# A change to a kernel

A Trainium2 kernel in raw Bass. Each change is traced through the code before it is run; then its result is given, and at the end why.

## The inputs

From the reference program:

~~~python
D_MODEL = 1024
BATCH = 1
SEQ = 1024
DEPTH = 1
SSM_WIDTH = D_MODEL // 2
SSM_GROUP = 16
SSM_GROUPS = SSM_WIDTH // SSM_GROUP
SSM_STATE = 64
SSM_CHUNK_MAX = 512
DT_MIN = 1e-3
DT_MAX = 1e-1
ATTN_HEADS = 8
HEAD_DIM = 64
ATTN_WIDTH = ATTN_HEADS * HEAD_DIM
IDX_HEADS = 8
IDX_DIM = 64
IDX_SCALE = (IDX_HEADS * IDX_DIM) ** -0.5
TOPK_MAX = 256
Q_BLOCK = 128
RMS_EPS = 1e-6
IN_WIDTHS = (
    SSM_WIDTH,
    SSM_WIDTH,
    ATTN_WIDTH,
    HEAD_DIM,
    HEAD_DIM,
    ATTN_WIDTH,
    IDX_HEADS * IDX_DIM,
    IDX_DIM,
    IDX_HEADS,
    D_MODEL,
    D_MODEL,
)
IN_COLS = sum(IN_WIDTHS)
IN_SPLITS = tuple(int(s) for s in np.cumsum(IN_WIDTHS)[:-1])
D_MIX = 2 * D_MODEL
D_ATT = D_MIX // 2
ATT_HEAD_DIM = 64
ATT_HEADS = D_ATT // ATT_HEAD_DIM
ATT_STEPS = 128
DILATIONS = (1, 4, 16)
D_SSM = D_MIX - D_ATT
SSM_HEAD_DIM = 64
SSM_HEADS = D_SSM // SSM_HEAD_DIM
SSM_GROUPS_2 = 2
SSM_STATE_2 = 128
CONV_WIDTH = 4
CHUNK = 128
NORM_EPS = 1e-5
def setup_inputs(seed=0):
    out = dict(first_inputs(seed))
    for name, value in second_inputs(seed + 1).items():
        if name != "x":
            out[name + "_2"] = value
    return out
def setup_inputs(seed=0):
    import zlib
    import numpy as np
    out = dict(_drawn_inputs(seed))
    spreads = {}
    factors = {'norm_g': 8.0,
     'b_mod': 8.0,
     'a_re': 64.0,
     'a_im': 64.0,
     'b_re': 64.0,
     'b_im': 64.0,
     'c_re': 64.0,
     'c_im': 64.0,
     'log_dt': 64.0,
     'b_glu': 50.274,
     'conv_b_2': 3.46,
     'ln_b_2': 2.676}
    for name, (base, spread) in spreads.items():
        noise = np.random.default_rng([zlib.crc32(name.encode()), seed]).standard_normal(out[name].shape)
        drawn = base * np.exp(spread * noise) if base else spread * noise
        out[name] = __import__('jax').numpy.asarray(drawn.astype(out[name].dtype))
    for name, factor in factors.items():
        out[name] = (out[name] * factor).astype(out[name].dtype)
    return out
~~~

## The kernel

This version passes the check below. Parts that the changes do not touch are left out, as marked.

~~~python
from contextlib import ExitStack
import numpy as np
import concourse.bass as bass
from concourse import mybir
F32 = mybir.dt.float32
BF16 = mybir.dt.bfloat16
ALU = mybir.AluOpType
ACT = mybir.ActivationFunctionType
AX_X = mybir.AxisListType.X
P = 128
SEQ = 1024
D = 1024
KD = D // P
NT = SEQ // P
# ... lines 15 to 18 left out
PG = 16
SUB = 4
NCH = SEQ // SUB
BATCH_PAIRS = 4
# ... lines 23 to 25 left out
IDX_SCALE = 512.0 ** -0.5
ATTN_SCALE = 0.125
RMS_EPS = 1e-6
NORM_EPS = 1e-5
HEADS2 = 16
RES = 4
# ... lines 32 to 37 left out
SLOPES = [2.0 ** (-8.0 * (h + 1) / HEADS2) for h in range(HEADS2)]
BIG = 1.0e30
# ... lines 40 to 50 left out
    at, out = 0, {}
# ... lines 52 to 55 left out
PARAMS, NPARAM = prefix([
# ... lines 57 to 61 left out
CONSTS, NCONST = prefix([
    ("ident", 128), ("ones", 128), ("tri", 128), ("step", 256), ("ahead_fill", 128), ("ahead_big", 128)])
# ... lines 64 to 70 stand in the diff
SPARE_CHUNK = 16
FLAG_STEPS = 7
# ... lines 73 to 75 left out
def chunk_plan():
    slots, hole = [list(range(8)), list(range(8, 16))], SPARE_CHUNK
    loaded, made = {}, {}
    for n, name in enumerate(LOADS):
        h = half_of(n)
        loaded[name] = made[name] = sorted(slots[h])
        if name in PLANAR:
            made[name] = [hole] + loaded[name][:7]
            hole = loaded[name][7]
        slots[h] = made[name]
    return loaded, made
LOADED_AT, MADE_AT = chunk_plan()
def chunk_runs(name):
    at, runs = LOADED_AT[name], []
    for k in range(8):
        if k and at[k] == at[k - 1] + 1 and at[k] != SPARE_CHUNK:
            runs[-1][1] += 1
# ... lines 93 to 98 stand in the diff
EARLY_PAIR = 4
BETWEEN_TURNS = {4 * n + 2 * share: (EARLY_PAIR + n, share) for n in range(4) for share in (FIRST_HALF, SECOND_HALF)}
# ... lines 101 to 107 left out
SMALL_COLS = 216
NORM_PARTS = ((0, 2), (2, 4), (4, 8))
MOD_ORDER = (0, 2, 1, 3)
MOD_COLS = 128
# ... lines 112 to 119 stand in the diff
        units += [(name, i) for i in range(count.get(name, 8))]
    units[0:14] = FIRST_ORDER + LATER_ORDER
    a = first["out0"]
# ... lines 123 to 126 left out
    first = {name: u + 3 * (u >= a) for name, u in first.items()}
# ... lines 128 to 130 left out
    first = {name: u + (u >= a) for name, u in first.items()}
# ... lines 132 to 134 left out
UNITS, FIRST = unit_plan()
# ... lines 136 to 139 left out
LOW, HIGH = 0, 1
PRODUCTS = ((LOW, HIGH), (HIGH, LOW), (HIGH, HIGH))
# ... lines 142 to 144 left out
COUNTED = (4, 5, 6, 7)
# ... lines 146 to 155 left out
    made = []
    for pair in range(24):
# ... lines 158 to 162 left out
def unit_bank(u):
    if UNITS[u][0] in ("gb1", "gate0", "gate1"):
        return 0
    if UNITS[u][0] in ("q", "zs0", "zs1") or UNITS[u] in LATER_ORDER:
# ... lines 167 to 174 stand in the diff
    for v in range(u - 1, -1, -1):
# ... lines 176 to 182 stand in the diff
            return ctx.enter_context(nc.sbuf_tensor(name, shape, F32))
        def sem(name):
            return ctx.enter_context(nc.semaphore(name))
        W = sb("W", [P, 2, LOADW])
        hT = sb("hT", [P, KD, SEQ])
# ... lines 188 to 191 left out
        ps = ctx.enter_context(nc.psum_tensor("ps", [P, 8, BANK], F32))
        def area(a, n, pattern=None, **k):
            v = arena[:, a:a + n]
            return v.rearrange(pattern, **k) if pattern else v
# ... lines 196 to 200 left out
        def parts(v):
            b = v.bitcast(BF16)
            names = "abc"[:len(v.shape) - 2]
            lead = " ".join(names)
            return b.rearrange(f"p {lead} (n two) -> p {lead} n two", two=2)
        def low(v):
            b = parts(v)
            return b[:, :, LOW] if len(v.shape) == 2 else b[:, :, :, LOW]
        def high(v):
            b = parts(v)
            return b[:, :, HIGH] if len(v.shape) == 2 else b[:, :, :, HIGH]
        def planes(v):
            return v.bitcast(BF16).rearrange("p (two t) -> p t two", two=2)
        def block_planes(v):
            return v.bitcast(BF16).rearrange("p (b two t) -> p b t two", two=2, t=P)
        def h_parts(k, t0, n):
            return hT[:, k, :].bitcast(BF16).rearrange("p (two t) -> p t two", two=2)[:, t0:t0 + n, :]
# ... lines 218 to 279 left out
        pair_q, pair_vT, pair_k = ([area(16384 + 1024 * (3 * s + n), 1024) for s in range(2)] for n in range(3))
        pair_v = [v.rearrange("p (t c) -> p t c", t=NT) for v in pair_vT]
        mixA = area(8192, 8192, "p (f t) -> p f t", f=KD)
        pair_far = [area(24576 + 1024 * s, 1024, "p (c r f) -> p c r f", c=2, r=RES) for s in range(2)]
        squared = area(28288, 512)
# ... lines 285 to 290 stand in the diff
                   cols=[[area(28160 + 512 * (2 * s + x), 512) for x in range(2)] for s in range(2)])
        at2 = dict(rows=[[area(22528 + 512 * (2 * s + x), 512) for x in range(2)] for s in range(2)],
                   cols=area(26624, 2048, "p (s x c) -> p s x c", s=2, x=2))
# ... lines 294 to 301 left out
        rs = little(8)
# ... lines 303 to 316 left out
        rss = little(8)
# ... lines 318 to 334 left out
        s_unit = sem("unit_multiplied")
        s_free = sem("unit_evacuated")
# ... lines 337 to 346 left out
        s_tanh = sem("pair_gate_tanh")
        s_yg = sem("pair_rows_gained")
# ... lines 349 to 354 stand in the diff
        s_csil = sem("silu_c_ready")
# ... lines 356 to 384 left out
        s_xr = sem("residual_loaded")
# ... lines 386 to 393 left out
        s_back = [sem(f"{n}_gate_back") for n in ("first", "second")]
# ... lines 395 to 414 left out
        s_nrm = {n: [sem(f"{n}_{w}") for w in names] for n, names in
                 (("ssm", ("squares", "mean", "root", "inverse", "transposed", "placed")),
                  ("att", ("squares", "mean", "root", "inverse")))}
# ... lines 418 to 420 left out
        s_att = [{w: sem(f"att1_{w}") for w in ("scores", "biased", "exp", "inverse", "scaled", "transposed",
                                                "weighted", "read")},
                 {w: sem(f"att2_{w}") for w in ("scores", "biased", "exp", "inverse", "scaled", "transposed", "copied",
                                                "weighted", "read")}]
        s_att[0]["copied"] = [sem(f"att1_copied{x}") for x in range(2)]
        block = ctx.enter_context(nc.Block())
        def unit_end(name):
            return max(u for u, (load, _) in enumerate(UNITS) if load == name) + 1
# ... lines 429 to 435 left out
        def loads_done(n):
            return 16 * sum(len(chunk_runs(LOADS[m])) for m in range(n + 1) if half_of(m) == half_of(n))
        def chunks(at, n):
# ... lines 439 to 444 stand in the diff
            q = u - FIRST["ga0"]
# ... lines 446 to 453 left out
        items2 = [(j, i, i, j) for j in range(HEADS2 // 2) for i in range(NT)]
        def pair_gate(j):
            return mixA[:, j, :] if j else y2_sum
# ... lines 457 to 480 left out
        count = 0
# ... lines 482 to 495 left out
        def _(sp):
# ... lines 497 to 502 stand in the diff
                    sp.wait_ge(s_unit, unit_end(LOADS[n - 2]))
                else:
                    sp.wait_ge(s_mcol, MOD_ORDER.index(n) + 1)
# ... lines 506 to 508 left out
            def sums_row(m):
                c, g = chunk_of(m)
                if m >= 2:
# ... lines 512 to 517 stand in the diff
                nc.sync.dma_start(XR0[:, t0:t1, :], x[t0 * P:t1 * P].rearrange("(t p) d -> p t d", p=P))\
                    .then_inc(s_x[part], 16)
            tokens(0)
            tokens(1)
            nc.sync.dma_start(ck[:, 0:256], consts[:, 0:256]).then_inc(s_con, 16)
            for m in MOD_ORDER[:2]:
                nc.sync.dma_start(mod_weights(m), mods[m]).then_inc(s_modw[m], 16)
            nc.sync.dma_start(small_w, first_weights.rearrange("p (k n) -> p k n", k=KD)).then_inc(s_smallw, 16)
            for m in MOD_ORDER[2:]:
                nc.sync.dma_start(mod_weights(m), mods[m]).then_inc(s_modw[m], 16)
            tokens(2)
            load(0)
# ... lines 530 to 535 stand in the diff
                if name == "xbc2":
                    sp.wait_ge(s_cume, 1)
                    nc.sync.dma_start(sums_dram, sumsT).then_inc(s_sums, 16)
                    sp.wait_ge(s_sums, 16)
# ... lines 540 to 556 left out
                if name in SPILLED:
                    for u in range(FIRST[name], unit_end(name)):
                        slot, _ = spill_slot(u)
                        at_ = (4 * int(name[2]) + UNITS[u][1] // 2) * SEQ + (UNITS[u][1] % 2) * 512
                        sp.wait_ge(s_free, u + 1)
                        nc.sync.dma_start(gates_dram[int(name[1] == "b"), :, at_:at_ + 512], stage[slot])\
                            .then_inc(s_spill[slot], 16)
                        if u == FIRST["gb1"] + 5:
                            load(LOADS.index("gate1"))
# ... lines 566 to 571 stand in the diff
            sp.wait_ge(s_out, 16 * NT)
        @block.gpsimd
        def _(pool):
            chain = [0]
            def link(ins):
                chain[0] += 1
                ins.then_inc(s_g, 1)
                pool.wait_ge(s_g, chain[0])
            def mult(o, a, b):
                return nc.gpsimd.tensor_tensor(o, a, b, ALU.mult)
            def split(name, pieces=(0, 8)):
                n = LOADS.index(name)
                pool.wait_ge(s_w[n % 2], loads_done(n))
                for k in range(*pieces):
                    v = chunks(LOADED_AT[name][k], 1)
                    if name in PLANAR:
                        to = planes(chunks(MADE_AT[name][k], 1))
                        nc.gpsimd.tensor_copy(to[:, :, HIGH], high(v))
                        last = nc.gpsimd.tensor_tensor(to[:, :, LOW], v, high(v), ALU.subtract)
                        if k < 7:
                            link(last)
                    else:
                        last = nc.gpsimd.tensor_tensor(low(v), v, high(v), ALU.subtract)
                if pieces[1] == 8:
                    last.then_inc(s_pack, 1)
                    pool.wait_ge(s_pack, SPLIT_LOADS.index(name) + 1)
# ... lines 598 to 729 left out
            nc.gpsimd.dma_start(dist, alibi[0]).then_inc(s_alibi, 16)
            nc.gpsimd.dma_start(nlog, alibi[1]).then_inc(s_alibi, 16)
            for t in range(NT):
                pool.wait_ge(s_x2, t + 1)
                nc.gpsimd.dma_start(x2_dram[t], XR[:, t, :]).then_inc(s_x2st, 16)
            for name in ("xbc1", "xbc2", "zs0", "zs1"):
                split(name)
# ... lines 737 to 743 stand in the diff
                    nc.gpsimd.tensor_tensor(y2_sum, y2_sum, pair_y, ALU.add).then_inc(s_yacc, 1)
                else:
                    pool.wait_ge(s_ysq, 1)
                for half in range(2):
                    pool.wait_ge(s_yg, 2 * j + half + 1)
                    v = mixA[:, j, half * 512:half * 512 + 512]
                    nc.gpsimd.tensor_tensor(low(v), v, high(v), ALU.subtract).then_inc(s_alow, 1)
# ... lines 751 to 753 left out
            for j in range(8):
# ... lines 755 to 769 stand in the diff
        @block.tensor
        def _(pe):
            mm = nc.tensor.matmul
# ... lines 773 to 911 left out
                                      tiles["cols"][g % 2][x][:, j * P:(j + 1) * P], start=(b0 + j == 0), stop=(b0 + j == i))
# ... lines 913 to 945 left out
                                                               tiles["rows"][m % 2][x][:, (b0 + j) * P:(b0 + j + 1) * P],
# ... lines 947 to 956 left out
            def of_residue(v, r, first, n):
                return v.rearrange("p (s r) -> p r s", r=RES)[:, r, first:first + n]
# ... lines 959 to 966 stand in the diff
                    far = far_keys(i)
                    for x in range(2):
                        last = mm(ps[:, 2 + 2 * (n % 2) + x, far:window(i)], q[halves[x], i * P:(i + 1) * P],
# ... lines 970 to 978 left out
                def turn(m):
                    i, g = items[m][2], item_group[m]
                    far, near = far_keys(i), min(i + 1, 2)
                    for x in range(2):
# ... lines 983 to 992 left out
                            last = nc.tensor.transpose(ps[0:n, 6 + x, 2 * P + c:3 * P + c], rows_[:, c:c + n], ident)
# ... lines 994 to 1000 stand in the diff
                        for q in range(4):
                            if what == "far":
# ... lines 1003 to 1268 left out
            def between_turns(n):
                if n in BETWEEN_TURNS:
                    i, share = BETWEEN_TURNS[n]
                    unit(FIRST["pair0"] + i, share)
            turn_tiles(Z, s_gated, s_nrm["ssm"][4], s_nrm["ssm"][5], between_turns)
# ... lines 1274 to 1288 stand in the diff
            pe.wait_ge(s_yacc, 7)
            for t in range(NT):
                last = mm(ps[:, 4, t:t + 1], y2_sum[:, t * P:(t + 1) * P], ones[:, 0:1], start=True, stop=True)
            last.then_inc(s_nrm["att"][0], 1)
# ... lines 1293 to 1298 left out
        def _(act):
            A = nc.scalar.activation
            chain = [0]
            def link(ins):
                chain[0] += 1
                ins.then_inc(s_a, 1)
                act.wait_ge(s_a, chain[0])
            def evac(u):
# ... lines 1307 to 1376 left out
                elif name[:4] == "pair":
                    j = int(name[4])
                    what, h = PAIR_UNITS[i]
                    span = slice(h * 512, h * 512 + 512)
                    if what == "z":
                        A(pair_gate(j)[:, span], bank, ACT.Tanh, scale=0.5).then_inc(s_tanh, 1)
# ... lines 1383 to 1399 stand in the diff
                    evac(u)
            def pair_close(j):
                act.wait_ge(s_att[1]["read"], 4 * j + 4)
                for half in range(2):
                    span = slice(half * 512, half * 512 + 512)
                    A(mixA[:, j, span], pair_y[:, span], ACT.Copy, scale=par("attg")[:, j:j + 1]).then_inc(s_yg, 1)
# ... lines 1406 to 1412 left out
                        t = tiles["rows"][n % 2][x][:, 0:keys]
# ... lines 1414 to 1419 left out
                        t = tiles["rows"][n % 2][x][:, 0:keys]
# ... lines 1421 to 1628 left out
            A(rss, rss, ACT.Sqrt).then_inc(s_nrm["ssm"][2], 1)
# ... lines 1630 to 1632 left out
            for n in range(16):
                act.wait_ge(s_nrm["ssm"][4], n + 1)
                k, half = turned(n)
# ... lines 1636 to 1649 stand in the diff
            pair_close(7)
            act.wait_ge(s_nrm["att"][1], 1)
            A(rs, rs, ACT.Sqrt).then_inc(s_nrm["att"][2], 1)
            for t in range(NT):
                act.wait_ge(s_ln[0], t + 1)
                A(rss[:, t:t + 1], rss[:, t:t + 1], ACT.Sqrt).then_inc(s_ln[1], 1)
        @block.vector
        def _(dve):
            chain = [0]
            V = nc.vector
            def link(ins):
                chain[0] += 1
                ins.then_inc(s_v, 1)
                dve.wait_ge(s_v, chain[0])
            def mult(o, a, b):
                return V.tensor_tensor(o, a, b, ALU.mult)
            def pair_attention(sems, items, groups, tiles, bias_of, close, between):
# ... lines 1667 to 1672 left out
                        V.tensor_copy(tiles["cols"][g % 2][x][:, 0:nb * P],
                                      ps[:, turned_bank(i, b0, x), 0:nb * P]).then_inc(sems["copied"][x], 1)
# ... lines 1675 to 1677 left out
                for n in range(len(items) + 1):
# ... lines 1679 to 1684 left out
                            V.tensor_tensor_reduce(tiles["rows"][n % 2][x][:, 0:keys],
                                                   ps[:, 2 + 2 * x:4 + 2 * x, :].rearrange("p a b -> p (a b)")[:, 0:keys],
                                                   bias_of(items[n], x), 1.0, BIG, ALU.add, ALU.min,
                                                   mneg4[:, (n % 2) * 2 + x:(n % 2) * 2 + x + 1]).then_inc(sems["biased"], 1)
# ... lines 1689 to 1692 left out
                    if n < len(items):
                        dve.wait_ge(sems["exp"], 2 * n + 2)
                        two = slice((n % 2) * 2, (n % 2) * 2 + 2)
                        V.reciprocal(rden[:, two], den[:, two]).then_inc(sems["inverse"], 1)
                    if n >= 1:
                        for group in groups[n - 1][1:]:
# ... lines 1699 to 1705 stand in the diff
                        dve.wait_ge(sems["transposed"], 2 * g + x + 1)
                        if m >= 2:
                            dve.wait_ge(sems["weighted"], m // 2)
                        to = at2["cols"][:, m % 2, x]
                        far = far_turned(i)
                        if far % P == 0:
                            cols = slice(0 if i else P, 2 * P + far)
# ... lines 1713 to 1718 left out
                def v_copies(n):
                    (j, what), g = V_TURNS[n], v_group[n]
                    for c in range(2):
# ... lines 1722 to 1726 left out
                        else:
                            V.tensor_copy(pair_vT[j % 2][:, c * 512:c * 512 + 512], ps[:, 6 + c, :]).then_inc(sems["copied"], 1)
                for n in range(len(items) + 2):
                    if n < len(items):
# ... lines 1731 to 1733 left out
                            dve.wait_ge(sems["transposed"], 2 * item_group[n - 2] + 2)
# ... lines 1735 to 1742 stand in the diff
                        dve.wait_ge(sems["weighted"], n // 2)
                        close(n - 3, ps[:, 1, 0:2 * P]).then_inc(sems["read"], 1)
                    if n < len(items):
                        dve.wait_ge(sems["exp"], 2 * n + 2)
                        two = slice((n % 2) * 2, (n % 2) * 2 + 2)
                        V.reciprocal(rden[:, two], den[:, two]).then_inc(sems["inverse"], 1)
# ... lines 1749 to 2165 left out
            for m in range(16):
# ... lines 2167 to 2192 left out
                dve.wait_ge(s_free, FIRST["zs0"] + m + 1)
# ... lines 2194 to 2203 stand in the diff
                link(V.reciprocal(out, out))
                V.tensor_scalar(out, out, 1.0 / ALPHA, None, ALU.mult).then_inc(mean_done, 1)
            dve.wait_ge(s_nrm["ssm"][0], 16)
            link(V.tensor_reduce(rss, ssp[:, 0:2 * NT].rearrange("p (t j) -> p t j", t=NT), AX_X, ALU.add))
            V.tensor_scalar(rss, rss, 1.0 / D, NORM_EPS, ALU.mult, ALU.add).then_inc(s_nrm["ssm"][1], 1)
            inverse_roots(rss, s_nrm["ssm"][3], (s_nrm["ssm"][2], 1))
            for n in range(16):
# ... lines 2211 to 2213 left out
                V.scalar_tensor_tensor(low(v), ps[:, 4 + n % 4, :], par("ssmg")[:, k:k + 1], high(v),
                                       ALU.mult, ALU.subtract).then_inc(s_nrm["ssm"][5], 1)
# ... lines 2216 to 2234 stand in the diff
                def natural(v):
# ... lines 2236 to 2248 stand in the diff
            inv_ln = rss
            def row_norm(t):
                row, mean, root = res[:, t, :], row_mean[:, t, 0:1], inv_ln[:, t:t + 1]
                link(V.bn_aggr(row_mean[:, t, :], row_stats[:, t].rearrange("p c n -> p (c n)")))
                V.tensor_scalar(root, row_mean[:, t, 1:2], NORM_EPS / ALPHA ** 2, None, ALU.add).then_inc(s_ln[0], 1)
# ... lines 2254 to 2270 left out
def arrange(inputs):
    a = {k: np.asarray(v) for k, v in inputs.items()}
    w_in, w_in2 = a["w_in"][0], a["w_in_2"][0]
    def tiles(w, cols=None):
# ... lines 2275 to 2278 left out
    at = {}
# ... lines 2280 to 2282 left out
        at[name] = w_in[:, pos:pos + n]
        pos += n
    q2, k2, v2, z2, zs2, xbc2, dt2 = np.split(w_in2, np.cumsum([1024, 1024, 1024, 1024, 1024, 1536]), axis=1)
    made = {
        "small": np.concatenate([at["k"], at["ki"], at["v"], at["wi"], dt2], axis=1),
        "qi": at["qi"], "xa": at["xa"], "za": at["za"], "q": at["q"], "zb": at["zb"],
        "glu": a["w_glu"][0], "ao": a["w_a_o"][0], "bo": a["w_b_o"][0]}
    for n in range(6):
        made[f"mod{n}" if n < 4 else f"gate{n - 4}"] = a["w_mod"][0][:, 512 * n:512 * n + 512]
    for n in range(2):
        cols = slice(512 * n, 512 * n + 512)
        made[f"ga{n}"], made[f"gb{n}"] = at["ga"][:, cols], at["gb"][:, cols]
        made[f"out{n}"], made[f"zs{n}"] = a["w_out"][0][:, cols], zs2[:, cols]
# ... lines 2296 to 2304 stand in the diff
    loads = np.stack([tiles(made[n]) for n in LOADS])
    mods = np.stack([tiles(made[f"mod{n}"]) for n in range(4)])
    first_weights = made["small"].reshape(KD, P, SMALL_COLS).transpose(1, 0, 2).reshape(P, KD * SMALL_COLS)
    params = np.zeros((P, NPARAM), np.float32)
# ... lines 2309 to 2333 left out
    rows = np.ascontiguousarray(np.broadcast_to(np.stack(
        [a["b_mod"][0][2048:], a["final_g"], a["ln_g_2"][0], a["ln_b_2"][0]])[:, None, :], (4, P, D)))
    r = np.arange(P)
    consts = np.zeros((P, NCONST), np.float32)
    token = RES * (r % RUN) + r // RUN
    ahead = (r[None, :] > r[:, None]).astype(np.float32)
    for name, v in (("ident", np.eye(P)), ("tri", r[:, None] <= r[None, :]), ("ones", 1.0),
                    ("step", np.arange(NCH)[None, :]), ("ahead_fill", ahead * CAUSAL_FILL), ("ahead_big", ahead * BIG)):
        consts[:, CONSTS[name]] = v
    s = token // RES
# ... lines 2344 to 2351 stand in the diff
    from concourse import mybir as _mybir
    from concourse.bass_utils import run_bass_kernel_spmd as _run
    nc = _bacc.Bacc("TRN2", target_bir_lowering=False, num_devices=1)
    arrays, args = {}, []
    for name, v in arrange(inputs).items():
        v = _np.ascontiguousarray(v)
        arrays[f"in_{name}"] = v
        args.append(nc.dram_tensor(f"in_{name}", v.shape, _mybir.dt.float32, kind="ExternalInput").ap())
    out = nc.dram_tensor("out_0", (SEQ, D), _mybir.dt.float32, kind="ExternalOutput").ap()
    x2 = nc.dram_tensor("x2_scratch", (NT, P, D), _mybir.dt.float32, kind="Internal").ap()
# ... lines 2362 to 2367 stand in the diff
~~~

## The check

Each version is built for the chip and then run in the instruction-level simulator with its race detector on. The run must end, and the outputs must be finite and agree with the reference within bounds. A version can fail by a data race, a semaphore race, a deadlock, NaN or inf, wrong values, a read of memory that it has not written, or a refusal by the build. The simulator fills memory that was never written with NaN and refuses most reads of bytes that still belong to an earlier tile. The race detector takes semaphore waits and drains, with what follows from them, as order. Queue order serves between TensorE's matmuls and transposes, except in the row-tile case below; on another engine it does not order a compute instruction's write after an earlier compute instruction's read, whatever the distance. It also counts as data races, when nothing orders them, two engines on one PSUM bank and 32-partition quadrant, reads included; two matmuls from different row tiles of one tiling mode into one bank and quadrant; and two Pool instructions in which different Q7 cores both read or both write the same 16 partitions, the cores being counted from each operand's start partition. A wait on an engine's compute instruction covers its earlier compute instructions. Most reads of SBUF or PSUM bytes last written under another tensor's name are refused, padding included.

## Change 1, to the kernel above

~~~diff
--- before.py
+++ after.py
@@ -64,7 +64,7 @@
 def weight_plan():
     loads = ["qi", "q", "xa", "za", "ga0", "ga1", "gb0", "glu",
              "zb", "ao", "gb1", "gate0", "gate1", "bo", "out0", "out1", "xbc0", "xbc1", "xbc2", "zs0", "zs1"]
-    loads += ["pair0", "woS0", "woS1"] + [f"pair{j}" for j in range(1, 8)] + ["woA0", "woA1"]
+    loads += ["pair0", "woS0", "woS1", "woA0", "woA1"]
     return loads
 LOADS = weight_plan()
 PLANAR = ("out0", "zs0", "zs1", "woS0", "woS1", "woA0", "woA1")
@@ -93,6 +93,23 @@
         else:
             runs.append([k, 1])
     return runs
+GROUPS = 14
+PER_GROUP = 7
+A11, A12, A21, A22, S1, S2, S4 = range(7)
+B11, B21, B22, T1, T2, T3, T4 = range(7)
+BLOCK_PRODUCTS = ((A11, B11, True), (A12, B21, False), (S2, T2, True), (A21, T3, True), (A22, T4, False),
+                  (S1, T1, True), (S4, B22, False))
+ALL_PRODUCTS = GROUPS * PER_GROUP
+def ring_plan():
+    hole = LOADED_AT["woS1"][7]
+    early, late = MADE_AT["woS0"], MADE_AT["woS1"]
+    spare = [SPARE_CHUNK + 1 + q for q in range(4)]
+    return [early[0:4] + spare[0:3], early[4:8] + [spare[3], hole, late[0]], late[1:8]]
+RING = ring_plan()
+def group_product(j, i, place):
+    if place and i % 4 == 3:
+        return None
+    return PER_GROUP * (2 * (j - 1) + i // 4) + 2 * (i % 4) + place
 PAIR_UNITS = (("q", 0), ("q", 1), ("k", 0), ("k", 1), ("v", 0), ("v", 1), ("z", 0), ("z", 1))
 FIRST_HALF, SECOND_HALF = 0, 1
 AHEAD = 2
@@ -112,8 +129,7 @@
 WARM_PRODUCTS = 10
 def unit_plan():
     count = {"small": 6, "glu": 16, "ao": 16, "bo": 16, "gate0": 1, "gate1": 1}
-    for j in range(8):
-        count[f"pair{j}"] = len(PAIR_UNITS)
+    count["pair0"] = len(PAIR_UNITS)
     units, first = [], {}
     for name in ["small"] + LOADS:
         first[name] = len(units)
@@ -167,8 +183,8 @@
         return u % 2
     if UNITS[u][0] == "xa":
         return UNITS[u][1] % WIDE_BANKS
-    if UNITS[u][0][:4] == "pair":
-        return UNITS[u][1] % 2 if UNITS[u][0] == "pair0" else 0
+    if UNITS[u][0] == "pair0":
+        return UNITS[u][1] % 2
     return (u + 2) % WIDE_BANKS
 INDEX_FILLERS = index_fillers()
 def bank_before(u):
@@ -176,7 +192,8 @@
         if unit_bank(v) == unit_bank(u):
             return v
     return None
-def layer_kernel(nc, x, mods, first_weights, loads, params, consts, rows, alibi, out, x2_dram, gates_dram, q_dram, sums_dram):
+def layer_kernel(nc, x, mods, first_weights, loads, groups, params, consts, rows, alibi, out, x2_dram, gates_dram, q_dram,
+                 sums_dram, res_dram):
     ctx = ExitStack()
     with ctx:
         def sb(name, shape):
@@ -285,6 +302,11 @@
         TB = [area(28672 + 512 * x, WINDOW) for x in range(2)]
         dist, nlog = (pk[:, PARAMS["br"].start + WINDOW * n:PARAMS["br"].start + WINDOW * (n + 1)] for n in range(2))
         res = area(0, 8192, "p (t d) -> p t d", t=NT)
+        sums_of = [area(2048 * n, 2048, "p (k t) -> p k t", k=4) for n in range(4)]
+        whole_sum = [area(22528 + 2048 * n, 2048, "p (k t) -> p k t", k=4) for n in range(3)]
+        res_stage = [area(29696 + 512 * q, 512) for q in range(4)]
+        base, corner = area(29696, 512), area(30208, 512)
+        z_tanh = area(30720, 1024)
         lng = area(24576, 1024)
         lnb = area(25600, 1024)
         at1 = dict(rows=[[area(19968 + 1024 * (2 * s + x), 1024) for x in range(2)] for s in range(2)],
@@ -349,6 +371,16 @@
         s_ysq = sem("pair_rows_squared")
         s_yacc = sem("pair_squares_added")
         s_alow = sem("pair_rows_split")
+        s_raw = [sem(f"group_weights_loaded{r}") for r in range(3)]
+        s_block = sem("group_blocks_split")
+        s_prod = sem("group_product_made")
+        s_read = sem("group_product_read")
+        s_gated2 = sem("pair_gate_made")
+        s_resback = sem("state_rows_back")
+        s_tsum = sem("token_sums_made")
+        s_thigh = sem("token_sums_high")
+        s_tlow = sem("token_sums_low")
+        s_resst = [sem(f"state_rows_stored{q}") for q in range(4)]
         s_xadd = sem("residual_added")
         s_h2 = sem("second_hT_high")
         s_mixh = sem("ssm_mix_high")
@@ -439,6 +471,17 @@
             if at == SPARE_CHUNK:
                 return ck[:, CONSTS["step"].start:CONSTS["step"].start + 512]
             return W[:].rearrange("p a b -> p (a b)")[:, 512 * at:512 * (at + n)]
+        def block_at(at):
+            if at > SPARE_CHUNK:
+                v = hT[:, at - SPARE_CHUNK - 1, :].rearrange("p (two x) -> p two x", two=2)
+                return v[:, :, 256:512]
+            return chunks(at, 1).rearrange("p (two x) -> p two x", two=2)
+        def group_block(g, name):
+            return block_at(RING[g % 3][name])
+        def moved(what, k, part):
+            if what >= T1:
+                return planes(sums_of[what - T1][:, k, :])[:, :, part]
+            return h_parts(k + (0 if what == B11 else 4), 512 if what == B22 else 0, 512)[:, :, part]
         def spill_slot(u):
             if UNITS[u][0] == "gb1":
                 return 2, u - FIRST["gb1"]
@@ -497,6 +540,8 @@
             def load(n):
                 if LOADS[n] in ("gate1", "bo"):
                     sp.wait_ge(s_gsum, 1 if LOADS[n] == "gate1" else 2)
+                elif LOADS[n] in ("woA0", "woA1"):
+                    sp.wait_ge(s_prod, ALL_PRODUCTS)
                 elif LOADS[n] == "out0":
                     sp.wait_ge(s_unit, unit_end("gb1"))
                 elif n >= 2:
@@ -512,6 +557,19 @@
                     sp.wait_ge(s_dec, m - 1)
                 row = sums_dram[16 * c + 8 * g:16 * c + 8 * g + 8, :].rearrange("h l -> (h l)").unsqueeze(0).to_broadcast([P, 1024])
                 nc.sync.dma_start(sums_rows[m % 2].rearrange("p h l -> p (h l)"), row).then_inc(s_rows[m % 2], 16)
+            def load_group(g):
+                if g >= 3:
+                    sp.wait_ge(s_prod, PER_GROUP * (g - 2))
+                else:
+                    sp.wait_ge(s_unit, unit_end("woS0" if g < 2 else "woS1"))
+                for b in range(4):
+                    nc.sync.dma_start(group_block(g, b), groups[g][:, 512 * b:512 * b + 512].rearrange(
+                        "p (two x) -> p two x", two=2)).then_inc(s_raw[g % 3], 16)
+            def store_state_rows(name):
+                for i in range(8):
+                    sp.wait_ge(s_free, FIRST[name] + i + 1)
+                    cols = slice(512 * int(name[3]), 512 * int(name[3]) + 512)
+                    nc.sync.dma_start(res_dram[i, :, cols], res_stage[i % 4]).then_inc(s_resst[i % 4], 16)
             nc.sync.dma_start(pk[:, 0:EARLY_PARAMS], params[:, 0:EARLY_PARAMS]).then_inc(s_par, 16)
             def tokens(part):
                 t0, t1 = NORM_PARTS[part]
@@ -530,6 +588,13 @@
             nc.sync.dma_start(pk[:, EARLY_PARAMS:], params[:, EARLY_PARAMS:]).then_inc(s_par2, 16)
             nc.sync.dma_start(ck[:, 256:], consts[:, 256:]).then_inc(s_con2, 16)
             for n in range(1, len(LOADS)):
+                if LOADS[n] == "woA0":
+                    store_state_rows("woS0")
+                    load_group(0)
+                    load_group(1)
+                    store_state_rows("woS1")
+                    for g in range(2, GROUPS):
+                        load_group(g)
                 if LOADS[n] not in ("gate1", "bo", "out0"):
                     load(n)
                 name = LOADS[n - 1]
@@ -566,6 +631,9 @@
                     if name == "gb1":
                         load(LOADS.index("out0"))
                         load(LOADS.index("bo"))
+            for q in range(4):
+                sp.wait_ge(s_resst[q], 16 * 4)
+            nc.sync.dma_start(res, res_dram.rearrange("t p d -> p t d")).then_inc(s_resback, 16)
             for t in range(NT):
                 sp.wait_ge(s_ln[2], t + 1)
                 nc.sync.dma_start(out[t * P:(t + 1) * P, :], res[:, t, :]).then_inc(s_out, 16)
@@ -737,7 +805,21 @@
             split("pair0")
             split("woS0")
             split("woS1")
-            split("pair1")
+            def make_group(g):
+                pool.wait_ge(s_raw[g % 3], 64 * (g // 3 + 1))
+                v = [group_block(g, name) for name in range(PER_GROUP)]
+                if g == 0:
+                    pool.wait_ge(s_tsum, 2)
+                link(nc.gpsimd.tensor_tensor(v[S1], v[A21], v[A22], ALU.add))
+                nc.gpsimd.tensor_tensor(v[A21], v[A11], v[A21], ALU.subtract)
+                link(nc.gpsimd.tensor_tensor(v[S2], v[S1], v[A11], ALU.subtract))
+                if g == 1:
+                    pool.wait_ge(s_unit, unit_end("woS1"))
+                link(nc.gpsimd.tensor_tensor(v[S4], v[A12], v[S2], ALU.subtract))
+                for name, _, _ in BLOCK_PRODUCTS:
+                    nc.gpsimd.tensor_tensor(low(v[name]), v[name], high(v[name]), ALU.subtract).then_inc(s_block, 1)
+            make_group(0)
+            make_group(1)
             def pair_done(j):
                 if j:
                     pool.wait_ge(s_ysq, j + 1)
@@ -755,15 +837,19 @@
                 if j >= 1:
                     pair_done(j - 1)
                 if j == 7:
-                    pool.wait_ge(s_unit, unit_end("pair7"))
+                    pool.wait_ge(s_prod, ALL_PRODUCTS)
                     pool.wait_ge(s_x2st, 16 * NT)
                     nc.gpsimd.dma_start(hT[:], x2_dram.rearrange("t p d -> p t d")).then_inc(s_xr, 16)
-                split(f"pair{j + 2}" if j < 6 else f"woA{j - 6}")
+                    split("woA0")
+                    split("woA1")
+                for g in range(2 * j + 2, min(2 * j + 4, GROUPS)):
+                    make_group(g)
             pair_done(7)
             pool.wait_ge(s_att[1]["weighted"], 32)
             nc.gpsimd.dma_start(lng, rows[2]).then_inc(s_row, 16)
             nc.gpsimd.dma_start(lnb, rows[3]).then_inc(s_row, 16)
             pool.wait_ge(s_xr, 32)
+            pool.wait_ge(s_resback, 16)
             for t in range(NT):
                 nc.gpsimd.tensor_tensor(res[:, t, :], res[:, t, :], hT[:, t, :], ALU.add).then_inc(s_xadd, 1)
                 pool.wait_ge(s_xadd, t + 1)
@@ -959,8 +1045,10 @@
             def window_attention(sems, items, filler):
                 def scores(n):
                     j, i = items[n][3], items[n][2]
-                    if i == 0:
-                        pe.wait_ge(s_free, FIRST[f"pair{j}"] + 4)
+                    if i == 0 and j:
+                        pe.wait_ge(s_read, 2 * PER_GROUP * j)
+                    elif i == 0:
+                        pe.wait_ge(s_free, FIRST["pair0"] + 4)
                     if n >= 2:
                         pe.wait_ge(sems["biased"], 2 * (n - 1))
                     q, k = pair_q[j % 2], pair_k[j % 2]
@@ -994,7 +1082,10 @@
                         last.then_inc(sems["transposed"], 1)
                 def turn_v(n):
                     (j, what), g = V_TURNS[n], v_group[n]
-                    pe.wait_ge(s_free, FIRST[f"pair{j}"] + 6)
+                    if j:
+                        pe.wait_ge(s_read, PER_GROUP * (2 * j - 1))
+                    else:
+                        pe.wait_ge(s_free, FIRST["pair0"] + 6)
                     for c in range(2):
                         if g >= 1:
                             pe.wait_ge(sems["copied"], 2 * g - 1 + c)
@@ -1274,15 +1365,29 @@
             pe.wait_ge(s_nrm["ssm"][5], 16)
             units("woS0")
             units("woS1")
+            def product(p):
+                g, (left, right, first) = p // PER_GROUP, BLOCK_PRODUCTS[p % PER_GROUP]
+                pe.wait_ge(s_block, p + 1)
+                if p:
+                    pe.wait_ge(s_read, p)
+                if p < PER_GROUP and right >= T1:
+                    pe.wait_ge(s_tlow, 4)
+                v = group_block(g, left)
+                for k in range(4):
+                    w = parts(v[:, k // 2, P * (k % 2):P * (k % 2) + P])
+                    for a, b in PRODUCTS:
+                        last = mm(ps[:, 0, :], w[:, :, a], moved(right, k, b), start=(first and k == 0 and (a, b) == PRODUCTS[0]),
+                                  stop=(k == 3 and (a, b) == PRODUCTS[-1]), skip_group_check=True)
+                last.then_inc(s_prod, 1)
             def next_pair(n, place):
                 j, i = n // 8 + 1, n % 8
-                if j < 8 and n < 64:
-                    u = FIRST[f"pair{j}"]
-                    unit(u + i, place)
+                if j < 8 and group_product(j, i, place) is not None:
+                    product(group_product(j, i, place))
             pe.wait_ge(s_free, unit_end("woS1"))
             window_attention(s_att[1], items2, next_pair)
             pe.wait_ge(s_att[1]["read"], 32)
             wo = FIRST["woA0"]
+            pe.wait_ge(s_read, ALL_PRODUCTS)
             pe.wait_ge(s_alow, 14)
             for u in range(wo, wo + 4):
                 unit(u, 0)
@@ -1383,17 +1488,18 @@
                         return
                     if what == "q":
                         last = A(pair_q[j % 2][:, span].rearrange("p (t r s) -> p t r s", t=4, r=RES),
-                                 bank.rearrange("p (t s r) -> p t r s", t=4, r=RES), ACT.Copy, scale=-ATTN_SCALE)
+                                 bank.rearrange("p (t s r) -> p t r s", t=4, r=RES), ACT.Copy)
                     elif what == "k":
                         last = A(pair_k[j % 2][:, span], bank, ACT.Copy)
                     else:
-                        last = A(pair_vT[j % 2][:, span], bank, ACT.Copy, scale=0.5)
+                        last = A(pair_vT[j % 2][:, span], bank, ACT.Copy)
                 elif name[:3] == "woS":
                     if name == "woS0" and i == 0:
                         act.wait_ge(s_free, u)
                         act.wait_ge(s_nrm["ssm"][3], 1)
-                    cols = slice(512 * int(name[3]), 512 * int(name[3]) + 512)
-                    last = A(res[:, i, cols], bank, ACT.Copy, scale=rss[:, i:i + 1])
+                    if name == "woS1" or i >= 4:
+                        act.wait_ge(s_resst[i % 4], 16 * (2 * int(name[3]) + i // 4))
+                    last = A(res_stage[i % 4], bank, ACT.Copy, scale=rss[:, i:i + 1])
                 last.then_inc(s_free, 1)
             def evacs(name):
                 for u in range(FIRST[name], unit_end(name)):
@@ -1636,14 +1742,38 @@
                 A(high(mixS[:, k, half * 512:half * 512 + 512]), ps[:, 4 + n % 4, :], ACT.Copy,
                   scale=par("ssmg")[:, k:k + 1]).then_inc(s_mixh, 1)
                 between_turns(n)
-            evacs("woS0")
+            def sums_high(n):
+                act.wait_ge(s_tsum, n + 1)
+                t, f = ((0, 0), (2, 1), (1, 2), (3, 0))[n]
+                to = sums_of[t].bitcast(BF16).rearrange("p k (two t) -> p k two t", two=2)
+                A(to[:, :, HIGH, :], whole_sum[f], ACT.Copy).then_inc(s_thigh, 1)
+            for i in range(8):
+                evac(FIRST["woS0"] + i)
+                if i >= 4:
+                    sums_high(i - 4)
             evacs("woS1")
             def next_pair(n, place):
                 j, i = n // 8 + 1, n % 8
-                if j < 8:
-                    u = FIRST[f"pair{j}"]
-                    if place == 1:
-                        evac(u + i)
+                if j < 8 and i % 4 == 0:
+                    p = group_product(j, i, place)
+                    act.wait_ge(s_prod, p + 1)
+                    if not place:
+                        if n == 0:
+                            act.wait_ge(s_resst[0], 16 * 4)
+                        A(base, ps[:, 0, :], ACT.Copy).then_inc(s_read, 1)
+                    elif i:
+                        A(pair_q[j % 2][:, 0:512].rearrange("p (t r s) -> p t s r", t=4, r=RES),
+                          ps[:, 0, :].rearrange("p (t s r) -> p t s r", t=4, r=RES), ACT.Copy).then_inc(s_read, 1)
+                    else:
+                        A(mixA[:, j, 0:512], ps[:, 0, :], ACT.Copy).then_inc(s_read, 1)
+                if j < 8 and place == 1 and i == 3:
+                    act.wait_ge(s_read, PER_GROUP * (2 * j - 1))
+                    if j >= 2:
+                        act.wait_ge(s_gated2, j - 1)
+                    else:
+                        for q in (2, 3):
+                            act.wait_ge(s_resst[q], 16 * 4)
+                    A(z_tanh, mixA[:, j, :], ACT.Tanh, scale=0.5).then_inc(s_tanh, 1)
                 if place == 1 and i == 1 and j >= 2:
                     pair_close(j - 2)
             pair_attention(s_att[1], items2, at2, window, next_pair)
@@ -1699,7 +1829,7 @@
                             copies(n - 1, *group)
                     between(n)
                 closing(len(items) - 1)
-            def window_attention(sems, items, bias_of, close, extra):
+            def window_attention(sems, items, bias_of, close, early, extra):
                 def copies(m):
                     i, g = items[m][2], item_group[m]
                     for x in range(2):
@@ -1735,8 +1865,9 @@
                         for x in range(2):
                             at_ = (n % 2) * 2 + x
                             V.tensor_tensor_reduce(at2["rows"][n % 2][x][:, 0:window(i)], ps[:, 2 + at_, 0:window(i)],
-                                                   bias_of(items[n], x), 1.0, BIG, ALU.add, ALU.min,
+                                                   bias_of(items[n], x), -ATTN_SCALE, BIG, ALU.add, ALU.min,
                                                    mneg4[:, at_:at_ + 1]).then_inc(sems["biased"], 1)
+                        early(n)
                     if 1 <= n <= len(items):
                         copies(n - 1)
                     if n >= 3 and n % 2:
@@ -2194,10 +2325,10 @@
                 z_ = Z[:, c, g * 512:g * 512 + 512]
                 mult(z_, z_, y).then_inc(s_gated, 1)
                 dve.wait_ge(s_gated, m + 1)
-            def pair_gate_made(j, h):
-                u = FIRST[f"pair{j}"] + PAIR_UNITS.index(("z", h))
-                dve.wait_ge(s_tanh, 2 * j + h + 1)
-                v = pair_gate(j)[:, h * 512:h * 512 + 512]
+            def first_gate_made(h):
+                u = FIRST["pair0"] + PAIR_UNITS.index(("z", h))
+                dve.wait_ge(s_tanh, h + 1)
+                v = pair_gate(0)[:, h * 512:h * 512 + 512]
                 V.scalar_tensor_tensor(v, v, 1.0, ps[:, unit_bank(u), :], ALU.add, ALU.mult).then_inc(s_free, 1)
             def inverse_roots(out, mean_done, root_done):
                 dve.wait_ge(*root_done)
@@ -2216,19 +2347,42 @@
                 if n in BETWEEN_TURNS:
                     i, share = BETWEEN_TURNS[n]
                     if PAIR_UNITS[i][0] == "z" and share == SECOND_HALF:
-                        pair_gate_made(0, PAIR_UNITS[i][1])
+                        first_gate_made(PAIR_UNITS[i][1])
+            def h_block(k0, t0, part):
+                v = hT[:, k0:k0 + 4, :].bitcast(BF16).rearrange("p k (two t) -> p k two t", two=2)
+                return v[:, :, part, t0:t0 + 512]
+            def sums_low(t, f, n):
+                dve.wait_ge(s_thigh, n)
+                to = sums_of[t].bitcast(BF16).rearrange("p k (two t) -> p k two t", two=2)
+                V.tensor_tensor(to[:, :, LOW, :], whole_sum[f], to[:, :, HIGH, :], ALU.subtract).then_inc(s_tlow, 1)
+            f1, f3, f2 = whole_sum
+            for f, (k, t), (k2, t2) in ((f1, (0, 512), (0, 0)), (f3, (4, 512), (0, 512))):
+                link(V.tensor_tensor(f, h_block(k, t, HIGH), h_block(k2, t2, HIGH), ALU.subtract))
+                link(V.tensor_tensor(f, f, h_block(k, t, LOW), ALU.add))
+                V.tensor_tensor(f, f, h_block(k2, t2, LOW), ALU.subtract).then_inc(s_tsum, 1)
+            dve.wait_ge(s_tsum, 2)
+            link(V.tensor_tensor(f2, h_block(4, 512, HIGH), f1, ALU.subtract))
+            V.tensor_tensor(f2, f2, h_block(4, 512, LOW), ALU.add).then_inc(s_tsum, 1)
+            sums_low(0, 0, 1)
+            dve.wait_ge(s_tsum, 3)
+            dve.wait_ge(s_tlow, 1)
+            link(V.tensor_tensor(f1, h_block(4, 0, HIGH), f2, ALU.subtract))
+            V.tensor_tensor(f1, f1, h_block(4, 0, LOW), ALU.add).then_inc(s_tsum, 1)
+            sums_low(2, 1, 2)
+            sums_low(1, 2, 3)
+            sums_low(3, 0, 4)
             dve.wait_ge(s_alibi, 32)
             def bias2(it, x):
                 j, i = it[3], it[2]
                 t = TB[x]
                 if i == 0:
-                    link(V.scalar_tensor_tensor(t, dist, SLOPES[2 * j + x], nlog, ALU.mult, ALU.add))
+                    link(V.scalar_tensor_tensor(t, dist, -SLOPES[2 * j + x] / ATTN_SCALE, nlog, ALU.mult, ALU.add))
                 return t[:, WINDOW - window(i):WINDOW]
             def close2(m, o):
                 j, i = m // 8, m % 8
                 if i == 0:
-                    dve.wait_ge(s_free, unit_end(f"pair{j}"))
                     if j:
+                        dve.wait_ge(s_gated2, j)
                         dve.wait_ge(s_ysq, j)
                         dve.wait_ge(s_yacc, j - 1)
                 span = slice(i * P, (i + 2) * P)
@@ -2236,13 +2390,37 @@
                     return v.rearrange("p (t s r) -> p t s r", t=2, r=RES)
                 return mult(natural(pair_y[:, span]), o.rearrange("p (t r s) -> p t s r", t=2, r=RES),
                             natural(pair_gate(j)[:, span]))
+            def by_residue(v):
+                return v.rearrange("p (t s r) -> p t s r", t=4, r=RES)
+            def combine(n, place):
+                j, i = n // 8 + 1, n % 8
+                if j == 8 or i % 4 == 0:
+                    return
+                p = group_product(j, i, place)
+                if p is None:
+                    return
+                dve.wait_ge(s_prod, p + 1)
+                bank, q = ps[:, 0, :], p % PER_GROUP
+                first = mixA[:, j, :] if i < 4 else pair_q[j % 2]
+                second = pair_vT[j % 2] if i < 4 else pair_k[j % 2]
+                if q == 6 and i >= 4:
+                    to = first[:, 512:1024].rearrange("p (t r s) -> p t s r", t=4, r=RES)
+                    V.tensor_tensor(to, by_residue(bank), by_residue(base), ALU.add).then_inc(s_read, 1)
+                    return
+                if q == 3 and n == 1:
+                    dve.wait_ge(s_resst[1], 16 * 4)
+                to = {2: base, 3: corner, 4: second[:, 0:512], 5: second[:, 512:1024], 6: first[:, 512:1024]}[q]
+                V.tensor_tensor(to, bank, corner if q == 5 else base, ALU.add).then_inc(s_read, 1)
             def next_pair(n):
                 j, i = n // 8 + 1, n % 8
-                if j < 8 and i >= 6:
-                    pair_gate_made(j, i - 6)
-            window_attention(s_att[1], items2, bias2, close2, next_pair)
+                combine(n, 1)
+                if j < 8 and i == 4:
+                    dve.wait_ge(s_tanh, 2 + j)
+                    v = mixA[:, j, :]
+                    V.scalar_tensor_tensor(v, z_tanh, 1.0, v, ALU.add, ALU.mult).then_inc(s_gated2, 1)
+            window_attention(s_att[1], items2, bias2, close2, lambda n: combine(n, 0), next_pair)
             dve.wait_ge(s_nrm["att"][0], 1)
-            V.tensor_scalar(rs, ps[:, 4, 0:NT], 1.0 / D, NORM_EPS, ALU.mult, ALU.add).then_inc(s_nrm["att"][1], 1)
+            V.tensor_scalar(rs, ps[:, 4, 0:NT], 1.0 / D, 4.0 * NORM_EPS, ALU.mult, ALU.add).then_inc(s_nrm["att"][1], 1)
             inverse_roots(rs, s_nrm["att"][3], (s_nrm["att"][2], 1))
             dve.wait_ge(s_nrm["att"][3], 1)
             inv = rs
@@ -2296,9 +2474,13 @@
     order = np.concatenate([np.arange(P * ch, P * ch + P) for ch in CHANNELS])
     for n in range(3):
         made[f"xbc{n}"] = xbc2[:, order[512 * n:512 * n + 512]]
-    for j in range(8):
-        cols = slice(128 * j, 128 * j + 128)
-        made[f"pair{j}"] = np.concatenate([q2[:, cols], k2[:, cols], v2[:, cols], z2[:, cols]], axis=1)
+    made["pair0"] = np.concatenate([w[:, 0:128] for w in (q2, k2, v2, z2)], axis=1)
+    groups = []
+    for j in range(1, 8):
+        for pair in ((z2, v2), (q2, k2)):
+            blocks = [w[512 * h:512 * h + 512, 128 * j:128 * j + 128] for w in pair for h in range(2)]
+            groups.append(np.concatenate([b.reshape(4, P, P).transpose(1, 0, 2).reshape(P, 512) for b in blocks], axis=1))
+    groups = np.stack(groups)
     for j in range(2):
         cols = slice(512 * j, 512 * j + 512)
         made[f"woA{j}"], made[f"woS{j}"] = a["w_out_2"][0][:1024, cols], a["w_out_2"][0][1024:, cols]
@@ -2344,8 +2526,8 @@
     far = [P * (7 - c // RUN) + RES * (s[:, None] - c % RUN) for c in range(6 * RUN)]
     d = np.concatenate(far + [np.full((P, RUN), -1)] + [P * b + token[:, None] - r[None, :] for b in (1, 0)], axis=1)
     times = sum(((d >= 0) & (d % n == 0) & (d <= 128 * n)).astype(np.float64) for n in (1, 4, 16))
-    alibi = np.stack([d, np.where(times > 0, -np.log(np.maximum(times, 1)), BIG)]).astype(np.float32)
-    return {"x": a["x"][0], "mods": mods, "first_weights": first_weights, "loads": loads, "params": params, "consts": consts, "rows": rows, "alibi": alibi}
+    alibi = np.stack([d, np.where(times > 0, -np.log(np.maximum(times, 1)), BIG) / -ATTN_SCALE]).astype(np.float32)
+    return {"x": a["x"][0], "mods": mods, "first_weights": first_weights, "loads": loads, "groups": groups, "params": params, "consts": consts, "rows": rows, "alibi": alibi}
 def kernel(**inputs):
     import numpy as _np
     import concourse.bacc as _bacc
@@ -2362,6 +2544,7 @@
     gates = nc.dram_tensor("gates_scratch", (2, P, KD * SEQ), _mybir.dt.float32, kind="Internal").ap()
     queries = nc.dram_tensor("query_scratch", (P, 4 * SEQ), _mybir.dt.float32, kind="Internal").ap()
     sums = nc.dram_tensor("sums_scratch", (P, P), _mybir.dt.float32, kind="Internal").ap()
-    layer_kernel(nc, *args, out, x2, gates, queries, sums)
+    state_rows = nc.dram_tensor("state_rows_scratch", (NT, P, D), _mybir.dt.float32, kind="Internal").ap()
+    layer_kernel(nc, *args, out, x2, gates, queries, sums, state_rows)
     r = _run(nc, [arrays], core_ids=[0])
     return r.results[0]["out_0"].reshape(1, SEQ, D)
~~~

### Trace

1. Hunks in order.
 - `weight_plan` drops pair1..pair7, leaving woS0, woS1, woA0, woA1 after pair0.
 - `ring_plan`, `BLOCK_PRODUCTS` and `group_product` plan 14 groups of 7 products over three rings of 7 chunks.
 - `unit_plan` and `unit_bank` keep pair0 only.
 - Arena names: `sums_of` (0..8191), `whole_sum` (22528..28671), `res_stage` (29696..31743), `base`, `corner`, `z_tanh`.
 - 15 semaphores are added.
 - SP: `load_group`, `store_state_rows`, reload of `res`.
 - Pool: `make_group`, woA splits at j=7, a wait on `s_resback`.
 - PE: `product` in bank 0, with new waits in `scores` and `turn_v`.
 - ACT: unscaled q and v, staged woS rows, `sums_high`, reads of bank 0, one tanh per pair.
 - DVE: token sums, scale `-ATTN_SCALE`, `combine`, `s_gated2`, `4.0 * NORM_EPS`.
 - Host: `groups`, alibi divided by `-ATTN_SCALE`, a DRAM scratch.

2. Is the seven-product algebra right? Host blocks are first/h0, first/h1, second/h0, second/h1, which are A11, A12, A21, A22. Pool makes S1=A21+A22, A21:=A11-A21, S2=S1-A11, S4=A12-S2. DVE makes T1=B12-B11, T3=B22-B12, T2=B22-T1, T4=B21-T2. Bank 0 holds A11B11 (to `base`), then +A12B21 = C11. S2T2+base gives U2 in `base`. (A11-A21)T3+base gives U3 in `corner`. Adding A22T4 to the bank, plus `base`, gives U3+A22(B21-T2) = C21. S1T1+corner = C22. Adding S4B22, plus `base`, gives C12. The destinations match: `second` low, `second` high, `first` high.

3. Accumulation across a read: products 1, 4 and 6 have `first` False and continue bank 0. No other printed writer uses bank 0 in this phase: scores are in 2..5, turns in 6 and 7, weighted in 1. So the written bits stay set. `pe.wait_ge(s_read, p)` keeps PE off the bank during each read, and readers wait `s_prod >= p + 1`. ACT and DVE share `s_read`, yet each increment is released only by the next product, so no wait can be met by the wrong one.

4. Ring memory. Group 0 raw goes to `early[0:4]` after woS0 is multiplied. Its S blocks are `hT[:, 0..2]`, x 256:512 of both halves: tokens 512..1023 of both planes, that is B12. Readers of B12 are the f1 and f3 sums, closed by `pool.wait_ge(s_tsum, 2)`; pair0's PE reads are closed through `s_raw` from woS0's end. Group 1: S1 in `hT[:, 3]`, S2 in woS1's vacated chunk, S4 in `late[0]`, after `unit_end("woS1")`. Group 2 uses `late[1:8]`, loaded after woS1. Group 3 reloads ring 0 at `s_prod >= 7`; group 13 at 77, when group 10 (products 70..76) is done. `s_raw` counts: 64 for g=0, 128 for g=3, 320 for g=12.

5. Pool hazards inside `make_group`: S1 is linked before A21 is overwritten, S2's link covers A21, and S4 is linked before the splits. `low(v)` on the 3-D block takes the `[:, :, :, LOW]` branch, so the shapes hold.

6. Does Pool run late enough to deadlock? Body j makes groups 2j+2 and 2j+3 after `pair_done(j-1)`, whose rows come from `pair_close(j-1)` at n=8j+1. Group 2j+2 is first needed at n=8(j+1). Group 2j+3's load needs group 2j done, at n=8j+3; its use is at 8j+12. Groups 12 and 13 come at j=5, before `wait_ge(s_prod, 98)` at j=7. The woA splits stand under `if j == 7`. No cycle there.

7. Token sums: ACT order (0,0),(2,1),(1,2),(3,0) equals the `sums_low` order with counts 1..4. f1 is overwritten only after `s_tlow` 1, which covers the ACT and DVE reads of T1's sum, and after the linked f2 read. PE waits `s_tlow` 4 before product 2, the first to read a T. The at2 rows reuse `whole_sum[0]`: the first DVE write follows bias2's `link` at i=0, whose wait covers `sums_low`.

8. Staging: slot q is written four times. woS0 i≥4 waits 16, woS1 i<4 waits 32, woS1 i≥4 waits 48, all one store behind. SP stores woS0, loads groups 0 and 1, then stores woS1, so ACT is not starved. `base` waits `s_resst[0]` 64, `corner` waits `[1]` at n=1 (q=3), and `z_tanh` waits `[2]`, `[3]`. The reload of `res` over `sums_of` follows `load(woA0)` with all 98 products, and Pool's addition waits `s_resback`.

9. Pair buffers. For pair j, C21 goes to `pair_vT[j % 2]` at i=2, earlier than before. Could pair j-2's last weighted matmuls still read it? DVE's odd step i=1 waits `weighted >= n // 2` and closes items 6 and 7, so they are done. q goes in from i=4 and k at i=6 and 7, later still.

10. Gate: pair0 gives `s_tanh` 2, then one per pair; DVE waits `2 + j` at i=4. ACT's tanh waits `s_read >= 7(2j-1)`, the end of the z,v group. `z_tanh` reuse waits `s_gated2 >= j-1`. In close2 the removed `s_free` wait mattered for j=0; pair0's gate is written by DVE itself, and the link in bias2 orders it.

11. Numbers: (qk - slope·dist/0.125 + nlog/(-0.125))·(-0.125) restores the former value if the scale follows op0, and `BIG` comes back as 1e30. v without 0.5 doubles y; squares grow four times and `4.0 * NORM_EPS` matches. The q layout written "t s r" on both sides equals the old residue order.

12. Suspicion: `scores(8j)` waits `s_read >= 14j`, whose last product is issued at n=8j-1, place 0. If PE issued the scores ahead of that filler it would hang. The PE loop is left out. Likewise DVE's `extra(n)` at n=65 would give j=9, i=1 and wait for product 115; the call site is left out, while the `j == 8` test fits calls below 64 only. Neither is shown to fail.

13. Where `mixS`, `y2_sum` and `pair_y` lie is also left out, so overlap with `whole_sum` or `res_stage` cannot be settled.

14. Weighing: no printed line fails. The riskiest new access is the S blocks in hT's B12 quadrant, closed by `pool.wait_ge(s_tsum, 2)`. The remaining risk is the hidden issue order and hidden placements. The forecast is a pass.

Verdict before the run: it passes the check (chance of passing: 72 in 100).

### Result

The version passed the check. It also gave the right result on a Trainium2 chip.

## Why change 1 passed

A near version failed with a semaphore race:

~~~text
SemaphoreRace: Pool (I-1202) waits for semaphore $135 group_weights_loaded >= 64, which can be met by SP (I-249) (incremented it to 16), SP (I-250) (incremented it to 32), SP (I-251) (incremented it to 48), SP (I-252) (incremented it to 64) and also by SP (I-254) (incremented it to 80), SP (I-255) (incremented it to 96), SP (I-256) (incremented it to 112), SP (I-257) (incremented it to 128): on hardware the wait may pass after either.
~~~

From that version to this one (the hunks that bear on the fault; 3 others are left out):

~~~diff
--- before.py
+++ after.py
@@ -372,9 +372,10 @@
         s_yacc = sem("pair_squares_added")
         s_alow = sem("pair_rows_split")
-        s_raw = sem("group_weights_loaded")
+        s_raw = [sem(f"group_weights_loaded{r}") for r in range(3)]
         s_block = sem("group_blocks_split")
         s_prod = sem("group_product_made")
         s_read = sem("group_product_read")
         s_gated2 = sem("pair_gate_made")
+        s_resback = sem("state_rows_back")
         s_tsum = sem("token_sums_made")
         s_thigh = sem("token_sums_high")
@@ -564,5 +565,5 @@
                 for b in range(4):
                     nc.sync.dma_start(group_block(g, b), groups[g][:, 512 * b:512 * b + 512].rearrange(
-                        "p (two x) -> p two x", two=2)).then_inc(s_raw, 16)
+                        "p (two x) -> p two x", two=2)).then_inc(s_raw[g % 3], 16)
             def store_state_rows(name):
                 for i in range(8):
@@ -806,5 +807,5 @@
             split("woS1")
             def make_group(g):
-                pool.wait_ge(s_raw, 64 * (g + 1))
+                pool.wait_ge(s_raw[g % 3], 64 * (g // 3 + 1))
                 v = [group_block(g, name) for name in range(PER_GROUP)]
                 if g == 0:
~~~

The easiest place to break is the weight ring. SP issues `load_group(0)` and `load_group(1)` back to back, and nothing holds group 1's four DMAs until Pool has passed its wait for group 0. In the near version all groups increment one `s_raw`. Pool waited for 64, and the message lists I-249 to I-252 (16 to 64) and also I-254 to I-257 (80 to 128). Only `load_group` raises this semaphore, four times per group, so the counts 16 to 64 are group 0 and 80 to 128 are group 1.

The Trainium skill's page on DMA bandwidth and descriptors states the deciding rule. DMAs on one queue do not complete in order, so early engine increments of a later DMA can fill the count while an earlier transfer is unfinished.

Here `s_raw[g % 3]` gives each ring slot its own count, and Pool waits `64 * (g // 3 + 1)`. The next user of a slot comes three groups later, and a group g of 3 or more is issued only after `sp.wait_ge(s_prod, PER_GROUP * (g - 2))`. For group 3 that is 7 products. Each product needs `s_block`, which Pool raises after its wait for group 0, so no increment for group 3 can reach the wait for 64. The four DMAs within a group may share the semaphore, because the wait takes their full total.

The trace in hindsight. The forecast was right. The risk shown by the near version was not closed: step 4 recounts 64, 128 and 320 and the reload at `s_prod >= 7` correctly, but never asks whether group 1's completions could meet group 0's wait. Step 3 puts that question only to `s_read`.

Step 9 is false in "k at i=6 and 7": both halves of k are written at i=6 (q=4 and q=5), and i=7 (q=6) writes the second half of q. Its conclusion stands.

Steps 12 and 13 rested on left-out lines. The pass settles both hangs doubted in step 12. It also means that no overlap of the kind doubted in step 13 was caught.

To carry over. When a change prefetches several DMA groups into a ring and a consumer waits for one group's count, check that no later group's DMA on that semaphore can be issued before either the wait has passed or the increments it counts have all arrived. One semaphore per slot does this only if the slot's reload is ordered after that wait or after the increments it counts.
